# A change to a kernel

A Trainium2 kernel in raw Bass. Each change is traced through the code before it is run; then its result is given, and at the end why.

## The inputs

From the reference program:

~~~python
D_MODEL = 1024
BATCH = 1
SEQ = 512
DEPTH = 1
MIX_WIDTH = D_MODEL
GLA_HEADS = 4
GLA_DV = MIX_WIDTH // 2 // GLA_HEADS
GLA_DK = GLA_DV // 2
GLA_GATE_RANK = 16
GLA_GATE_NORM = 16.0
GLA_CHUNK = 64
SWA_HEAD_DIM = 64
SWA_Q_HEADS = MIX_WIDTH // 2 // SWA_HEAD_DIM
SWA_KV_HEADS = 2
SWA_BLOCK = 128
SWA_WINDOW = 128
REL_BUCKETS = 32
REL_MAX_DIST = 128
D_FF = 4 * D_MODEL
NORM_EPS = 1e-6
COL_SIZES = (
    GLA_HEADS * GLA_DK,
    GLA_HEADS * GLA_DK,
    GLA_HEADS * GLA_DV,
    GLA_HEADS * GLA_DV,
    2 * GLA_GATE_RANK,
    SWA_Q_HEADS * SWA_HEAD_DIM,
    SWA_KV_HEADS * SWA_HEAD_DIM,
    SWA_KV_HEADS * SWA_HEAD_DIM,
)
IN_COLS = int(sum(COL_SIZES))
SPLITS = [int(s) for s in np.cumsum(COL_SIZES)[:-1]]
DEPTH_2 = 2
HEAD_DIM = 64
Q_HEADS = 8
KV_HEADS = 2
GROUP = Q_HEADS // KV_HEADS
ATTN_WIDTH = Q_HEADS * HEAD_DIM
KV_WIDTH = KV_HEADS * HEAD_DIM
WINDOW = 128
BLOCK = 128
POOL_WIDTH = D_MODEL - ATTN_WIDTH
POOL_WINDOWS = (2, 4, 8, 16)
CONV_K = 31
def setup_inputs(seed=0):
    out = dict(first_inputs(seed))
    for name, value in second_inputs(seed + 1).items():
        if name != "x":
            out[name + "_2"] = value
    return out
def setup_inputs(seed=0):
    import zlib
    import numpy as np
    out = dict(_drawn_inputs(seed))
    spreads = {}
    factors = {'gla_norm': 2.888,
     'swa_sink': 64.0,
     'norm_mix_post': 2.937,
     'norm_mlp_pre': 10.244,
     'norm_mlp_post': 13.203,
     'a_sinks_2': 24.874,
     'c_dw_b_2': 15.511,
     'c_ln_b_2': 48.02,
     'pre_norm_2': 2.671,
     'post_norm_2': 11.351,
     'b_pool_scale_2': 3.141,
     'c_ln_g_2': 18.327}
    for name, (base, spread) in spreads.items():
        noise = np.random.default_rng([zlib.crc32(name.encode()), seed]).standard_normal(out[name].shape)
        drawn = base * np.exp(spread * noise) if base else spread * noise
        out[name] = __import__('jax').numpy.asarray(drawn.astype(out[name].dtype))
    for name, factor in factors.items():
        out[name] = (out[name] * factor).astype(out[name].dtype)
    return out
~~~

## The kernel

This version passes the check below. Parts that the changes do not touch are left out, as marked.

~~~python
import numpy as np
import concourse.bass as bass
from concourse import mybir
from contextlib import ExitStack
F32 = mybir.dt.float32
F32R = mybir.dt.float32r
I32 = mybir.dt.int32
ALU = mybir.AluOpType
ACT = mybir.ActivationFunctionType
AX = mybir.AxisListType
P = 128
TOK = 512
NBLK = TOK // P
D = 1024
KT = D // P
# ... lines 16 to 31 left out
PAIRED = 5
# ... lines 33 to 35 left out
DVE_TAPS = 18
ACT_TAPS = TAPS - DVE_TAPS
ADDS = ACT_TAPS - 1
TURN_TILES, TURN_CHUNKS = 4, 6
GATE_AT = (2, 5)
TURN_WORK = (((0, 0), (9, 1)), ((3, 2), (12, 3)), ((12, 4),), ((9, 5),))
TURN_AB = {0: 0, 1: 1, 3: 2, 4: 3}
# ... lines 43 to 45 left out
C_WIN, C_WOUT, C_UP0, C_DN0, C_UP1, C_DN1 = 0, 10, 14, 22, 30, 38
C_AIN, C_ABOUT, C_CAB, C_COUT, C_END = 46, 55, 59, 71, 75
E_WOUT, E_UP0, E_DN0, E_UP1, E_DN1 = 19, 27, 43, 51, 67
E_AIN, E_ABOUT, E_CAB, E_COUT = 75, 93, 101, 125
# ... lines 50 to 84 left out
class Chain:
    def __init__(self, eng, sem):
        self.eng, self.sem, self.n, self.reg, self.per = eng, sem, 0, None, 0
    def link(self, ins):
        self.n += 1
        ins.then_inc(self.sem, 1)
        self.eng.wait_ge(self.sem, self.n if self.reg is None else self.reg * self.per + self.n)
# ... lines 92 to 96 left out
def block_kernel(nc, a, out):
    ctx = ExitStack()
    with ctx:
# ... lines 100 to 112 left out
        resid = sb("resid", [P, KT, TOK])
        act_hi = sb("act_hi", [P, KT, TOK], F32R)
        act_lo = sb("act_lo", [P, KT, TOK], F32R)
        R = sb("R", [P, TOK])
# ... lines 117 to 133 left out
        o1 = m1("o1", [P, KT, TOK])
# ... lines 135 to 150 left out
        v1_tok = sA("v1_tok", [P, NBLK, P])
# ... lines 152 to 166 left out
        x_tok = at("x_tok", [P, NBLK, D], arena)
        relw = at("relw", [33, 8], arena + 4 * NBLK * D)
        hot = at("hot", [33, 512], arena + 4 * NBLK * D + 32)
        relF = at("relF", [8, 512], arena + 4 * NBLK * D + 32 + 2048)
        vec_rows = at("vec_rows", [V_N, P], arena + 4 * NBLK * D + 32 + 4096)
# ... lines 172 to 179 left out
        o2 = eA("o2", [P, KT, TOK])
# ... lines 181 to 184 left out
        v2_tok = eA("v2_tok", [P, NBLK, P])
# ... lines 186 to 196 left out
        pooled = eA("pooled", [P, 4, TOK])
        ty_e = at("ty_e", [P, 2, TOK], eA.pos[0])
        wcnt = at("wcnt", [P, 4, 16], eA.pos[0] + 4096)
        cA = arena_alloc(arena + 4 * KT * TOK)
        conv = cA("conv", [P, KT, TOK])
        gate = cA("gate", [P, KT, TOK])
        glu = cA("glu", [P, 2, CPAD + TOK])
        ab = cA("ab", [P, 2, TOK])
        taps = cA("taps", [P, KT, TAPS])
        tapw = cA("tapw", [P, TURN_TILES, TAPS + 1])
        prod = cA("prod", [P, 4, TOK])
        pacc = cA("pacc", [P, TOK])
# ... lines 209 to 215 stand in the diff
        psT = ctx.enter_context(nc.psum_tensor("psT", [P, 2, 512], F32))
        ps6 = ctx.enter_context(nc.psum_tensor("ps6", [P, 512], F32))
# ... lines 218 to 224 left out
        evac_done = sem("evac_done")
        x_in = [sem(f"x_in{b}") for b in range(NBLK)]
# ... lines 227 to 242 left out
        resid_done = sem("resid_done")
# ... lines 244 to 248 left out
        r_done = sem("r_done")
        ty_done = sem("ty_done")
# ... lines 251 to 268 left out
        o_done = sem("o_done")
# ... lines 270 to 309 left out
        ob_done = sem("ob_done")
        silu2_done = sem("silu2_done")
        taps_in = sem("taps_in")
        sig_done = sem("sig_done")
# ... lines 314 to 335 left out
        def kst(d, t):
            return o1[:, 2 * t + d, :].rearrange("p (b n) -> p b n", b=NBLK)
        def attention_unit(k, work):
# ... lines 339 to 342 left out
            return steps + work + ([("pv", k - 1)] if 1 <= k <= STEPS else [])
        def half_tiles(c):
            return [("tile", c, j, h) for j in range(2) for h in range(2)]
        def first_steps(c):
            return [("pair", c), ("evacuate", c, 0), ("evacuate", c, 1), ("split", c + 2),
                    ("evacuate", c + 1, 0), ("evacuate", c + 1, 1), ("split", c + 3),
                    ("tile", c + 2, 0), ("tile", c + 2, 1)]
        def mixer1_steps():
            steps = first_steps(0)
            steps += [("keys_values", 0), ("split", 4), ("tile", 3, 1)]
            k = 0
            for c in (4, 5, 6, 7, 8):
                for m, half in enumerate(half_tiles(c)[:2 if c == 8 else 4]):
                    work = [half]
                    if m == 0:
                        work.insert(0, ("split_hi", c + 1))
                    if m == 1:
                        work.insert(0, ("split_lo", c + 1))
                    if c in (6, 7) and m % 2:
                        work.append(("gla_values", 2 * (c - 6) + m // 2))
                    if 4 <= k <= 16:
                        if k >= 7 and k % 3 == 1:
                            work.append(("gla_keys", (k - 7) // 3))
                        if k <= 15:
                            work.append((("gla_gate", "gla_decay", "gla_scaled")[(k - 4) % 3], (k - 4) // 3))
                    steps += attention_unit(k, work)
                    k += 1
            rest = half_tiles(8)[2:] + half_tiles(9)
            steps += [("gla_dS", 0), rest[0], ("split_hi", 10), rest[1], ("split_lo", 10), ("gla_dS", 1), rest[2],
                      ("gla_A", 0), rest[3], ("gla_A", 1), ("gla_out", 0), rest[4],
                      ("gla_A", 2), ("gla_out", 1), ("gla_sum", 0), rest[5],
                      ("gla_A", 3), ("gla_out", 2), ("gla_sum", 1), ("attention_halves", 0),
                      ("gla_out", 3), ("gla_sum", 2)]
            return steps
        def mixer2_steps():
# ... lines 378 to 380 left out
            for c in (49, 50, 51, 52, 53):
                for m, half in enumerate(half_tiles(c)):
                    work = [half]
                    if m == 0:
                        work.insert(0, ("split_hi", c + 1))
                    if m == 1:
# ... lines 387 to 392 stand in the diff
            steps += [("split", 55), ("tile", 54, 0), ("tile", 54, 1), ("pool_out", 0)]
            return steps
        def window(layer, n):
            kbs = [b for b in (range(n - 1, n + 2) if layer == 0 else range(n - 1, n + 1)) if 0 <= b < NBLK]
# ... lines 397 to 399 left out
        QH, KH, KX, VT, VTOK, OO = (qs1, q2), (k1, k2), (k1x, k2x), (v1, v2), (v1_tok, v2_tok), (o1, o2)
# ... lines 401 to 405 left out
        def mixer_tile(c, j):
            if c < C_WOUT:
                e = 2 * c + j if c < 3 else (6 if c == 3 else 2 * c - 1 + j)
                return e, 2 + j if c == 1 else (0 if c == 3 else j)
# ... lines 410 to 417 stand in the diff
                sp.wait_ge(lo_done, c - 1)
            def load(slot, w, n0, rows0=0, width=CW):
                rows = w[rows0:rows0 + D, :].rearrange("(k p) n -> p k n", p=P)
                for kk in (slice(0, KT // 2), slice(KT // 2, KT)):
                    sp.dma_start(raw[:, slot, kk, 0:width], rows[:, kk, bass.ds(n0, width)])\
                      .then_inc(raw_ready[slot], 16)
            def load_plain(w, c0, n, n0=0):
                with sp.Fori(0, n // 2) as i:
                    for s in range(2):
                        wait_slot(i * 2 + (c0 + s))
                        load((c0 + s) % 2, w, i * (2 * CW) + (n0 + s * CW))
            w_in, w_out, w_up, w_down = a["w_in"][0], a["w_out"][0], a["w_up"][0], a["w_down"][0]
# ... lines 430 to 435 stand in the diff
                load_plain(w_up, cu, 8, half * FF // 2)
                with sp.Fori(0, 4) as i:
# ... lines 438 to 446 left out
            with sp.Fori(0, 2) as i:
                for s in range(TURN_CHUNKS):
                    slot = (C_CAB + s) % 2
                    wait_slot(i * TURN_CHUNKS + (C_CAB + s))
                    if s in GATE_AT:
                        load(slot, c_w_in, i * (2 * CW) + (2 * D + CW * GATE_AT.index(s)))
                        continue
                    for g in range(2):
                        sp.dma_start(raw[:, slot, :, g * P:(g + 1) * P],
                                     ab_cols[:, :, bass.ds(i * (TURN_TILES * P) + (g * D + TURN_AB[s] * P), P)])\
                          .then_inc(raw_ready[slot], 16)
            load_plain(a["c_w_out_2"][0], C_COUT, 4)
            for f in range(2 * NBLK):
                sp.wait_ge(fo_done[f % 2], f // 2 + 1)
                sp.dma_start(out[0, (f // 2) * P:(f // 2 + 1) * P, (f % 2) * 512:(f % 2 + 1) * 512],
                             o_tok[:, f, :]).then_inc(out_done, 16)
            sp.wait_ge(out_done, 16 * 2 * NBLK)
        @block.tensor
        def _(pe):
# ... lines 466 to 469 left out
            def w_tiles(slot, k, j):
                return w_hi[:, slot, k, j * P:(j + 1) * P], w_lo[:, slot, k, j * P:(j + 1) * P]
            def project(dst, slot, j):
                for k in range(KT):
                    last = mm3(dst, *w_tiles(slot, k, j), act_hi[:, k, :], act_lo[:, k, :], k == 0, k == KT - 1)
                last.then_inc(tile_done[j], 1)
            def project_pair(c, e, n, order=range(KT), between={}):
                if e:
                    pe.wait_ge(evac_done, e)
                order = list(order)
                def part(i, k, s):
                    if i == 0:
                        pe.wait_ge(lo_done, c + s + 1)
                    if s == 0 or i >= PAIRED:
                        pe.wait_ge(act_lo_done, 8 * n + i + 1)
                    for j in range(2):
                        last = mm3(acc[:, 2 * s + j, :], *w_tiles((c + s) % 2, k, j),
                                   act_hi[:, k, :], act_lo[:, k, :], i == 0, i == KT - 1)
# ... lines 488 to 498 stand in the diff
                for s in range(2):
                    pe.wait_ge(lo_done, c + (s + 1))
                    for j in range(2):
                        pe.wait_ge(evac_done, e + (2 * s + j - 3))
                        for i, k in enumerate(order):
# ... lines 504 to 507 left out
            for b in range(NBLK):
                pe.wait_ge(x_in[b], 16)
                for g in range(2):
                    m = 2 * b + g
                    if m >= 4:
                        pe.wait_ge(resid_done, m - 3)
                    for k in range(4):
                        last = pe.transpose(acc[:, m % 4, k * P:(k + 1) * P],
                                            x_tok[:, b, (4 * g + k) * P:(4 * g + k + 1) * P], ident[:, :])
# ... lines 517 to 523 left out
            def token_sums(n):
                pe.wait_ge(sqsum_done, 7 * (n + 1))
                pe.matmul(ps7[:, :], ones[:, :], sq_sum[:, :], start=True, stop=False)
                pe.wait_ge(sq_done, 8 * (n + 1))
                pe.matmul(ps7[:, :], ones[:, :], sq[:, 1, :], start=False, stop=True).then_inc(rsum_done, 1)
            last_in_bank = {}
            def mixer_tile_pe(c, j, half=None):
# ... lines 531 to 540 left out
                if bank in last_in_bank:
                    pe.wait_ge(evac_done, last_in_bank[bank] + 1)
# ... lines 543 to 553 left out
            def gla_sum(h):
                pe.wait_ge(ogsq_done, h + 1)
                if h >= 2:
                    pe.wait_ge(rr_done, h - 1)
                elif h == 0:
                    pe.wait_ge(kst_done, 4)
                else:
                    pe.wait_ge(o_done, 4)
                pe.matmul((ps6, ps7)[h % 2][:, :], ones[:, :], sq[:, h % 2, :], start=True, stop=True)\
                  .then_inc(ogsum_done, 1)
# ... lines 564 to 569 left out
            def ps7_free(layer, at):
# ... lines 571 to 573 left out
                if turns:
                    pe.wait_ge(o_done, turns)
# ... lines 576 to 579 left out
            def mixer_step_pe(layer, step, at):
                what, i = step[0], step[1]
                if what == "tile":
                    mixer_tile_pe(*step[1:])
# ... lines 584 to 591 stand in the diff
                        pe.wait_ge(bias1_in, 2 * 16)
                        for h in range(8):
                            if h >= 2:
# ... lines 595 to 597 left out
                    pe.wait_ge(evac_done, 6 if layer == 0 else E_AIN + 6)
                    pe.wait_ge(r_done, 1 if layer == 0 else 5)
                    for b in range(NBLK):
# ... lines 601 to 649 left out
                elif what == "gla_values":
                    pe.wait_ge(evac_done, mixer_tile(6 + i // 2, i % 2)[0] + 1)
                    ps7_free(layer, at)
                    for b in range(NBLK):
                        last = pe.transpose(ps7[:, b * P:(b + 1) * P], vaf[:, i % 2, b * P:(b + 1) * P], ident[:, :])
                    last.then_inc(vaT_done, 1)
                elif what == "gla_gate":
                    d, t = i % 2, i // 2
                    if i == 0:
                        pe.wait_ge(mix1_in, 16 * MIX1_LOADS)
                        pe.wait_ge(evac_done, 7)
# ... lines 661 to 663 left out
                elif what == "gla_keys":
                    pe.wait_ge(ks_done, i + 1)
                    ps6_free(layer, at)
                    for b in range(NBLK):
# ... lines 668 to 688 left out
                elif what == "gla_A":
# ... lines 690 to 693 left out
                    for d in range(2):
                        if i >= 1:
                            pe.wait_ge(Am_done, 2 * (i - 1) + d + 1)
                        for m in range(NBLK):
# ... lines 698 to 701 left out
                elif what == "gla_out":
# ... lines 703 to 707 left out
                    for m in range(NBLK):
# ... lines 709 to 720 left out
                elif what == "gla_sum":
                    gla_sum(i)
                elif what == "pool_out":
                    pe.wait_ge(mix2_in, 16 * MIX2_LOADS)
                    pe.wait_ge(o_done, 8)
                    pe.wait_ge(vtok_done, 2)
                    for g in range(4):
                        pe.wait_ge(pooled_done, g + 1)
                        dst = (ps6[:, :], ps7[:, :], psT[:, 0, :], psT[:, 1, :])[g]
                        pe.matmul(dst, pw[:, g, :], pooled[:, g, :], start=True, stop=True).then_inc(yb_ps, 1)
            for at, step in enumerate(STEPS_OF[0]):
                mixer_step_pe(0, step, at)
# ... lines 733 to 745 stand in the diff
                    with pe.Fori(0, 4) as i:
                        project_chunks(i * 2 + C_UP1, i * 4 + E_UP1)
                c0, e0 = (C_DN0, E_DN0) if half == 0 else (C_DN1, E_DN1)
                with pe.Fori(0, 2) as i:
                    for pair in range(2):
                        for kg in range(2):
                            pe.wait_ge(hlo_done, HID * half + 8 * (kg + 1))
                            pe.wait_ge(lo_done, i * 4 + (c0 + 2 * pair + kg + 1))
                            for j in range(2):
                                bank = 2 * pair + j
                                if kg == 0:
                                    pe.wait_ge(evac_done, i * 4 + (e0 + bank - 3))
# ... lines 758 to 761 left out
            token_sums(3)
# ... lines 763 to 765 left out
            project_pair(C_ABOUT, E_ABOUT, 4)
            project_chunks(C_ABOUT + 2, E_ABOUT + 4)
            token_sums(5)
            c_par = C_CAB
            pe.wait_ge(taps_in, 16)
            for k in range(KT):
# ... lines 772 to 779 stand in the diff
                pe.wait_ge(conv_step, k + 2)
                last = pe.matmul(ps6[:, :], ones[:, :], conv[:, k, :], start=k == 0, stop=k == KT - 1)
# ... lines 782 to 786 left out
            project_pair(C_COUT, E_COUT, 6)
            project_chunks(C_COUT + 2, E_COUT + 4)
            token_sums(8)
            for f in range(2 * NBLK):
                b, half = f // 2, f % 2
                pe.wait_ge(resid_done, 5 * KT if b else 4 * KT + 4 * (half + 1))
                if f >= 4:
                    pe.wait_ge(fo_done[f % 2], f // 2 - 1)
                for k in range(4):
                    last = pe.transpose(acc[:, f % 4, k * P:(k + 1) * P],
                                        resid[:, 4 * half + k, b * P:(b + 1) * P], ident[:, :])
                last.then_inc(fT_done, 1)
        @block.gpsimd
        def _(pool):
            chain = Chain(pool, pool_step)
            pool.memset(eps[:, :], EPS).then_inc(eps_set, 1)
            pool.wait_ge(eps_set, 1)
            chain.link(pool.memset(relw[32:33, :], -1e30))
# ... lines 805 to 824 left out
            def mixer_step_pool(layer, step):
# ... lines 826 to 833 left out
                elif what == "gla_scaled":
                    d, t = i % 2, i // 2
                    pool.wait_ge(evac_done, 11)
                    pool.wait_ge(eb_done, i + 1)
                    if d == 0:
                        pool.wait_ge(enb_done, i + 1)
                        pool.tensor_tensor(kint(d, t), ka[:, t, :], gx[:, :], ALU.mult).then_inc(kint_done, 1)
                    pool.wait_ge(ek_done, i + 1)
                    pool.tensor_tensor(bb[:, :], ka[:, t, :], gl[:, :], ALU.mult).then_inc(ks_done, 1)
                    if d == 1:
                        pool.wait_ge(ks_done, i + 1)
                        pool.tensor_tensor(kint(d, t), ka[:, t, :], gx[:, :], ALU.mult).then_inc(kint_done, 1)
# ... lines 846 to 849 left out
                elif what == "pool_window":
                    pool.wait_ge(evac_done, E_AIN + 2 * (5 + i // 2) + i % 2 + 1)
# ... lines 852 to 857 left out
                    for m in range(i + 1):
                        sh, lo = 1 << m, (2 << m) - 1
                        dst = wsum[:, m % 2, :]
                        chain.link(pool.tensor_tensor(dst[:, lo:], src[:, lo:], src[:, lo - sh:UPAD + TOK - sh], ALU.add))
                        src = dst
                    pool.tensor_tensor(src[:, UPAD:UPAD + 16], src[:, UPAD:UPAD + 16], wcnt[:, i, :], ALU.mult)\
# ... lines 864 to 876 left out
            with pool.Fori(0, 2) as i:
                def gated(t):
                    pool.wait_ge(sig_done, i * TURN_TILES + (t + 1))
                    pool.wait_ge(conv_step, i * TURN_TILES + (max(t - 1, 0) + 1))
                    pool.tensor_tensor(glu[:, t % 2, CPAD:], ab[:, 0, :], ab[:, 1, :], ALU.mult).then_inc(glu_done, 1)
                for t in range(TURN_TILES):
                    work = [(x * ADDS // DVE_TAPS + 1, TURN_AB[s]) for x, s in TURN_WORK[t] if s in TURN_AB]
                    for m in range(1, ACT_TAPS):
                        for x, tile in work:
# ... lines 886 to 893 left out
                        else:
                            pool.wait_ge(pacc_step, i * (TURN_TILES * ADDS) + (ADDS * (t + 1) + m - 1))
# ... lines 896 to 901 stand in the diff
            def exp_ln_tables():
                nc.scalar.preload_act_table_set("natural_log_exp_and_others")
            exp_ln_tables()
# ... lines 905 to 908 left out
            def split(c):
                slot = (c if isinstance(c, int) else c_par) % 2
                if isinstance(c, int):
                    act.wait_ge(raw_ready[slot], 32 * (c // 2 + 1))
                    if c >= 2:
                        act.wait_ge(tile_done[1], c - 1)
                else:
                    act.wait_ge(raw_ready[slot], c * 16 + 16 * (2 - slot))
                    act.wait_ge(tile_done[1], c - 1)
                if isinstance(c, int) and c == 3:
                    act.activation(w_hi[:, slot, :, 0:P], raw[:, slot, :, 0:P], ACT.Copy).then_inc(hi_done, 1)
                else:
                    act.activation(w_hi[:, slot, :, :], raw[:, slot, :, :], ACT.Copy).then_inc(hi_done, 1)
# ... lines 922 to 927 left out
            def token_scale(n, src=None):
                act.wait_ge(rsum_done, n + 1)
                chain.link(act.activation(R[:, :], ps7[:, :], ACT.Ln, bias=eps[:, 0:1], scale=1.0 / D))
                act.activation(R[:, :], R[:, :], ACT.Exp, scale=-0.5).then_inc(r_done, 1)
# ... lines 932 to 939 stand in the diff
            def halves(tensor, order, wait):
                for k in order:
                    wait(act, k)
                    act.activation(act_hi[:, k, :], tensor[:, k, :], ACT.Copy).then_inc(act_hi_done, 1)
            def mixer_step_act(layer, step):
                what, i = step[0], step[1]
                k = 16 * layer + i
                if what in ("split", "split_hi"):
                    split(i)
                elif what == "keys_values":
# ... lines 950 to 952 left out
                    act.wait_ge(evac_done, 6 if layer == 0 else E_AIN + 6)
# ... lines 954 to 956 left out
                    act.activation(VTOK[layer][:, :, :], ps7[:, :].rearrange("p (b n) -> p b n", b=NBLK), ACT.Copy)\
# ... lines 958 to 971 left out
                elif what == "turn":
                    o0 = o_tile(layer, 0)
                    act.wait_ge(oT_done, 4 * layer + i + 1)
                    act.activation(OO[layer][:, o0:o0 + 4, i * P:(i + 1) * P],
                                   ps7[:, :].rearrange("p (h n) -> p h n", h=4), ACT.Copy).then_inc(o_done, 1)
                elif what == "gla_values":
                    act.wait_ge(vaT_done, i + 1)
                    act.activation(va_tok[:, :, i * P:(i + 1) * P], ps7[:, :].rearrange("p (b n) -> p b n", b=NBLK),
                                   ACT.Copy).then_inc(vatok_done, 1)
                elif what == "gla_gate":
# ... lines 982 to 985 left out
                    chain.link(act.activation(gl[:, :], gx[:, :], ACT.Abs))
                    chain.link(act.activation(gl[:, :], gl[:, :], ACT.Exp, scale=-1.0))
# ... lines 988 to 997 left out
                elif what == "gla_keys":
                    act.wait_ge(kT_done, i + 1)
                    act.activation(kst(i % 2, i // 2), ps6[:, :].rearrange("p (b n) -> p b n", b=NBLK), ACT.Copy)\
                       .then_inc(kst_done, 1)
                elif what == "gla_out":
                    act.wait_ge(og_done, i + 1)
                    act.activation(o1[:, i, :], psT[:, i % 2, :], ACT.Copy).then_inc(og_out, 1)
                    act.wait_ge(og_out, i + 1)
                    if i >= 2:
                        act.wait_ge(ogsum_done, i - 1)
                    act.activation(sq[:, i % 2, :], o1[:, i, :], ACT.Square).then_inc(ogsq_done, 1)
# ... lines 1009 to 1028 stand in the diff
                if h >= 2:
# ... lines 1030 to 1035 stand in the diff
            boundary(0, V_PRE1)
            act.wait_ge(relf_ps, 1)
            act.activation(relF[:, :], ps6[0:8, :], ACT.Copy).then_inc(relf_sb, 1)
# ... lines 1039 to 1057 left out
            exp_ln_tables()
            halves(o1, (0, 1, 2, 3), lambda e, k: e.wait_ge(og_gated, k + 1))
            c_par = 0
            def plain_turns(c0, turns, last=True):
                nonlocal c_par
                c_par = c0 + 1
                with act.Fori(0, turns) as i:
                    for s in range(2):
                        c_par = c0 + s + 1
                        split(i * 2 + (c0 + s + 1))
            def squares_of_y(n, e, k0=0):
                for k in range(KT):
                    act.wait_ge(evac_done, e + k + 1)
                    square(n, k, y[:, k, :])
            def out_squares(n, c, e):
                for k in range(KT):
                    if k in (0, 2, 4) and c + 2 + k // 2 < C_END:
                        split(c + 2 + k // 2)
                    act.wait_ge(evac_done, e + k + 1)
                    square(n, k, y[:, k, :])
                if c + 5 < C_END:
                    split(c + 5)
            out_squares(1, C_WOUT, E_WOUT)
# ... lines 1081 to 1083 left out
            for half in range(2):
                cu, cd = (C_UP0, C_DN0) if half == 0 else (C_UP1, C_DN1)
                peeled = half == 0
                m0 = HID * half
                e_off = (E_UP0 if half == 0 else E_UP1 - HID)
                def up_tile(h_slot, idx, hid_ap, static_idx):
                    act.wait_ge(evac_done, idx + (e_off + 1))
# ... lines 1091 to 1097 left out
                if half == 0:
                    for s in range(2):
                        if s == 0:
                            split(cu + 2)
# ... lines 1102 to 1106 left out
                with act.Fori(0, 4 - first) as i:
                    for s in range(2):
                        c_par = cu + s + 1
                        split(i * 2 + (cu + 2 * first + s + 1))
# ... lines 1111 to 1115 left out
                else:
                    for p in range(4):
                        split(cd + 2 * p + 1)
                        split(cd + 2 * p + 2)
                        for j in range(2):
                            act.wait_ge(evac_done, E_DN1 + 2 * p + j + 1)
                            square(3, 2 * p + j, y[:, 2 * p + j, :])
                    split(C_AIN + 1)
# ... lines 1124 to 1141 left out
            with act.Fori(0, 2) as i:
                for t in range(TURN_TILES):
# ... lines 1144 to 1153 stand in the diff
                            act.wait_ge(glu_done, i * TURN_TILES + (t + 2))
                            act.wait_ge(tapw_done, i * 2 + 2)
# ... lines 1156 to 1161 left out
            act.wait_ge(evac_done, E_COUT)
            act.activation(gate[:, :, :], gate[:, :, :], ACT.Silu).then_inc(gsilu_done, 1)
            exp_ln_tables()
# ... lines 1165 to 1170 left out
            for k in range(KT):
# ... lines 1172 to 1174 left out
                if k >= 1:
                    act.wait_ge(yc_done, k)
# ... lines 1177 to 1182 stand in the diff
                act.wait_ge(fT_done, f + 1)
                act.activation(o_tok[:, f, :], acc[:, f % 4, :], ACT.Copy).then_inc(fo_done[0], 1)
        @block.vector
        def _(dve):
            chain = Chain(dve, dve_step)
            c_par = 0
            def split(c):
                slot = (c if isinstance(c, int) else c_par) % 2
                cols = slice(0, P) if isinstance(c, int) and c == 3 else slice(0, CW)
                dve.wait_ge(hi_done, c + 1)
                dve.tensor_tensor(w_lo[:, slot, :, cols], raw[:, slot, :, cols],
                                  w_hi[:, slot, :, cols].bitcast(F32), ALU.subtract).then_inc(lo_done, 1)
            def evac_scaled(c, j, bank, dst, rows=P):
                dve.wait_ge(tile_done[j], c + 1)
                dve.tensor_tensor(dst, acc[0:rows, bank, :], R[0:rows, :], ALU.mult).then_inc(evac_done, 1)
            def lo_of_scaled(n, k, gain):
                dve.wait_ge(act_hi_done, 8 * (0, 2, 3, 5)[n] + k + 1)
                dve.scalar_tensor_tensor(out=act_lo[:, k, :], in0=resid[:, k, :],
                                         scalar=vec[:, gain + k:gain + k + 1],
                                         in1=act_hi[:, k, :].bitcast(F32), op0=ALU.mult, op1=ALU.subtract)\
                   .then_inc(act_lo_done, 1)
            def boundary(n, post, gain, tmp):
# ... lines 1205 to 1212 stand in the diff
                        lo_of_scaled(n, k - 1, gain)
                if gain is not None:
                    lo_of_scaled(n, KT - 1, gain)
            def lower_halves(tensor, order, n, first):
                for m, k in enumerate(order):
                    dve.wait_ge(act_hi_done, 8 * n + first + m + 1)
                    dve.tensor_tensor(act_lo[:, k, :], tensor[:, k, :], act_hi[:, k, :].bitcast(F32), ALU.subtract)\
                       .then_inc(act_lo_done, 1)
            def mixer_tile_dve(c, j):
                e, bank = mixer_tile(c, j)
                if c == 0 and j == 0:
                    dve.wait_ge(r_done, 1)
                if c == C_AIN and j == 0:
                    dve.wait_ge(r_done, 5)
# ... lines 1227 to 1257 left out
            def mixer_step_dve(layer, step):
                what, i = step[0], step[1]
                k = 16 * layer + i
                if what in ("split", "split_lo"):
                    split(i)
# ... lines 1263 to 1265 left out
                elif what == "softmax":
# ... lines 1267 to 1277 left out
                    dve.scalar_tensor_tensor(out=lg[:, :, 1:1 + w], in0=acc[:, 2:4, 0:w], scalar=QSCALE,
                                             in1=BIAS[layer][:, 2 * hp:2 * hp + 2, b0:b0 + w],
                                             op0=ALU.mult, op1=ALU.add).then_inc(logits_done, 1)
# ... lines 1281 to 1283 left out
                    dve.tensor_scalar(sm[:, :, 1], sm[:, :, 0], -1.0, None, ALU.mult).then_inc(negmax_done, 1)
                elif what == "pv":
# ... lines 1286 to 1291 left out
                    dve.tensor_tensor(OQ[layer][:, i % 4, :].rearrange("p (j d) -> p j d", j=2),
                                      ps6[:, 0:P].rearrange("p (j d) -> p j d", j=2),
                                      sm[:, :, 3:4].to_broadcast([P, 2, 64]), ALU.mult).then_inc(oq_done, 1)
# ... lines 1295 to 1301 left out
                elif what == "gla_decay":
# ... lines 1303 to 1305 left out
                    chain.link(dve.scalar_tensor_tensor(out=gx[:, :], in0=gx[:, :], scalar=0.0, in1=gl[:, :],
# ... lines 1307 to 1311 left out
                    dve.tensor_tensor_scan(bb[:, rev], restart[:, :], gx[:, rev], 0.0, ALU.mult, ALU.add)\
# ... lines 1313 to 1319 left out
                elif what == "gla_scaled":
# ... lines 1321 to 1327 left out
                    dve.scalar_tensor_tensor(out=qdec(d, t), in0=qa[:, t, :], scalar=QSCALE, in1=eb[:, :],
                                             op0=ALU.mult, op1=ALU.mult).then_inc(qdec_done, 1)
                elif what == "gla_dS":
# ... lines 1331 to 1333 left out
                    for m in range(NCH - 1):
                        for d in range(2):
# ... lines 1336 to 1340 left out
                            else:
                                dve.wait_ge(S_done, count - 1)
                                ins = dve.scalar_tensor_tensor(out=S[:, i, d, to, :], in0=S[:, i, d, n, :],
                                                               scalar=decay[:, d, i, n:n + 1], in1=src,
                                                               op0=ALU.mult, op1=ALU.add)
                            ins.then_inc(S_done, 1)
                            count += 1
                elif what == "gla_A":
                    for d in range(2):
# ... lines 1350 to 1354 left out
                        mask = masks[:, d:d + 1, :].bitcast(I32).to_broadcast([P, NBLK, P])
                        dve.copy_predicated(Am[:, i % 2, d, :].rearrange("p (m c) -> p m c", c=P), mask,
                                            acc[:, 2 + d, :].rearrange("p (m c) -> p m c", c=P)).then_inc(Am_done, 1)
# ... lines 1358 to 1366 stand in the diff
                       .then_inc(pooled_done, 1)
                elif what == "attention_gate":
                    for h in range(4):
                        dve.wait_ge(silu2_done, h + 1)
                        if h == 0:
# ... lines 1372 to 1379 stand in the diff
                        src = (ps6[:, :], ps7[:, :], psT[:, 0, :], psT[:, 1, :])[g]
                        dve.scalar_tensor_tensor(out=o2[:, 4 + g, :], in0=src, scalar=vec[:, V_PSC + g:V_PSC + g + 1],
                                                 in1=gb2[:, g, :], op0=ALU.mult, op1=ALU.mult).then_inc(ob_done, 1)
                        if g >= 1:
                            lower_halves(o2, (3 + g,), 4, 3 + g)
                    lower_halves(o2, (7,), 4, 7)
            def gla_normed(h):
                dve.wait_ge(rr_done, h + 1)
                dve.tensor_tensor(o1[:, h, :], o1[:, h, :], (bb, eb)[h % 2][:, :], ALU.mult).then_inc(on_done, 1)
            def out_tiles(c, e):
                for k in range(KT):
                    if k in (0, 2, 4) and c + 2 + k // 2 < C_END:
                        split(c + 2 + k // 2)
                    dve.wait_ge(tile_done[k % 2], c + k // 2 + 1)
# ... lines 1394 to 1399 stand in the diff
                dve.tensor_copy(resid[:, 4 * g:4 * g + 4, b * P:(b + 1) * P],
                                acc[:, m % 4, :].rearrange("p (k n) -> p k n", k=4)).then_inc(resid_done, 1)
            dve.wait_ge(vec_done, 1)
# ... lines 1403 to 1410 stand in the diff
            gla_normed(2)
            gla_normed(3)
            for h in range(4):
# ... lines 1414 to 1416 left out
                dve.scalar_tensor_tensor(out=o1[:, h, :], in0=o1[:, h, :], scalar=vec[:, V_GN:V_GN + 1],
                                         in1=ga[:, h, :], op0=ALU.mult, op1=ALU.mult).then_inc(og_gated, 1)
                if h >= 1:
                    lower_halves(o1, (h - 1,), 1, 4 + h - 1)
            lower_halves(o1, (3,), 1, 7)
            out_tiles(C_WOUT, E_WOUT)
            boundary(1, V_POST1, V_PREM, ty)
            dve.wait_ge(r_done, 3)
            def up_tile(j, bank, c, e, m, hid_ap, ring_free):
# ... lines 1426 to 1428 left out
                dve.scalar_tensor_tensor(out=zt[:, j, :], in0=acc[:, bank, :], scalar=0.0, in1=R[:, :],
                                         op0=ALU.max, op1=ALU.mult).then_inc(evac_done, 1)
            for half in range(2):
                cu, cd = (C_UP0, C_DN0) if half == 0 else (C_UP1, C_DN1)
                eu, ed = (E_UP0, E_DN0) if half == 0 else (E_UP1, E_DN1)
                first = 1 if half == 0 else 0
                if half == 0:
                    split(cu + 2)
# ... lines 1437 to 1441 left out
                with dve.Fori(0, 4 - first) as i:
                    for s in range(2):
                        c_par = cu + s + 1
                        split(i * 2 + (cu + 2 * first + s + 1))
# ... lines 1446 to 1453 left out
                with dve.Fori(0, 2) as i:
                    for pair in range(2):
                        for kg in range(2):
                            c_par = cd + kg + 1
                            split(i * 4 + (cd + 2 * pair + kg + 1))
                        for j in range(2):
# ... lines 1460 to 1463 left out
                            if half == 0:
                                dve.tensor_scalar(yt, bank, 1.0, None, ALU.mult).then_inc(evac_done, 1)
                            else:
                                dve.tensor_tensor(yt, bank, yt, ALU.add).then_inc(evac_done, 1)
            split(C_AIN + 1)
# ... lines 1469 to 1472 left out
            boundary(3, V_POST2A, V_PRE2B, ty_c)
            dve.wait_ge(r_done, 7)
# ... lines 1475 to 1477 left out
            with dve.Fori(0, 2) as i:
                def chunk_out(s):
                    c = C_CAB + s
                    for j in range(2):
                        dve.wait_ge(tile_done[j], i * TURN_CHUNKS + (c + 1))
                        bank = acc[:, (2 * s + j) % 4:(2 * s + j) % 4 + 1, :]
                        R3 = R[:, :].rearrange("p (a n) -> p a n", a=1)
                        if s in TURN_AB:
                            if j == 0:
                                dve.wait_ge(glu_done, i * TURN_TILES + (TURN_AB[s] + 1))
                            dst = ab[:, j:j + 1, :]
                        else:
                            dst = gate[:, bass.ds(i * 4 + (2 * GATE_AT.index(s) + j), 1), :]
                        dve.tensor_tensor(dst, bank, R3, ALU.mult).then_inc(evac_done, 1)
# ... lines 1492 to 1496 left out
                for t in range(TURN_TILES):
                    vsteps = DVE_TAPS + 1
                    for m in range(DVE_TAPS):
# ... lines 1500 to 1506 stand in the diff
                            dve.wait_ge(tapw_done, i * 2 + 2)
                            dve.wait_ge(glu_done, i * TURN_TILES + (t + 2))
# ... lines 1509 to 1512 left out
                        if m == 0:
                            ins = dve.tensor_scalar(sums, src, tapw[:, t, 0:1], tapw[:, t, TAPS:TAPS + 1],
                                                    ALU.mult, ALU.add)
                        elif m == 1:
                            ins = dve.tensor_scalar(sums, src, tapw[:, t, 1:2], None, ALU.mult)
                        else:
                            ins = dve.scalar_tensor_tensor(out=sums, in0=src, scalar=tapw[:, t, m:m + 1], in1=sums,
                                                           op0=ALU.mult, op1=ALU.add)
# ... lines 1521 to 1531 left out
            dve.wait_ge(r_done, 8)
            dve.wait_ge(cen_done, KT)
            for k in range(KT + 2):
                if k < KT:
                    dve.tensor_tensor(conv[:, k, :], conv[:, k, :], R[:, :], ALU.mult).then_inc(cn_done, 1)
                if 1 <= k <= KT:
# ... lines 1538 to 1543 left out
                    dve.tensor_tensor(yc[:, m % 2, :], conv[:, m, :], gate[:, m, :], ALU.mult).then_inc(yc_done, 1)
# ... lines 1545 to 1550 left out
            dve.wait_ge(r_done, 9)
            boundary(4, V_POST2B, None, ty_c)
            for f in range(1, 2 * NBLK, 2):
# ... lines 1554 to 1576 left out
~~~

## The check

Each version is built for the chip and then run in the instruction-level simulator with its race detector on. The run must end, and the outputs must be finite and agree with the reference within bounds. A version can fail by a data race, a semaphore race, a deadlock, NaN or inf, wrong values, a read of memory that it has not written, or a refusal by the build. The simulator fills memory that was never written with NaN and refuses most reads of bytes that still belong to an earlier tile.

## Change 1, to the kernel above

~~~diff
--- before.py
+++ after.py
@@ -209,7 +209,7 @@
         vacc = cA("vacc", [P, 2, TOK])
         mu = cA("mu", [P, TOK])
         yc = cA("yc", [P, 2, TOK])
-        ty_c = cA("ty_c", [P, 2, TOK])
+        ty_c = cA("ty_c", [P, 4, TOK])
         tap_rows = at("tap_rows", [TAPS, D], cA.pos[0])
         o_tok = at("o_tok", [P, 2 * NBLK, 512], arena + 4 * KT * TOK)
         acc = ctx.enter_context(nc.psum_tensor("acc", [P, 4, 512], F32))
@@ -387,6 +387,8 @@
                         work.insert(0, ("split_lo", c + 1))
                     if c in (51, 52) and m % 2:
                         work.append(("pool_window", 2 * (c - 51) + m // 2))
+                    if k in (11, 13, 15, 19):
+                        work.append(("pooled", (11, 13, 15, 19).index(k)))
                     steps += attention_unit(k, work) if k < STEPS + 2 else work
                     k += 1
             steps += [("attention_gate", 0)]
@@ -410,8 +412,6 @@
             return E_AIN + 2 * (c - C_AIN) + j, 2 + j if c == C_AIN + 1 else j
         @block.sync
         def _(sp):
-            for b in range(NBLK):
-                sp.dma_start(x_tok[:, b, :], a["x"][0, b * P:(b + 1) * P, :]).then_inc(x_in[b], 16)
             def wait_slot(c):
                 if isinstance(c, int) and c < 2:
                     return
@@ -430,6 +430,9 @@
             for c, n0 in enumerate((QS, QS + CW, KS, ZA, QA, KA, VA, VA + CW, GA, GA + CW)):
                 wait_slot(c)
                 load(c % 2, w_in, n0, 0, P if n0 == ZA else CW)
+                if c == 0:
+                    for b in range(NBLK):
+                        sp.dma_start(x_tok[:, b, :], a["x"][0, b * P:(b + 1) * P, :]).then_inc(x_in[b], 16)
             load_plain(w_out, C_WOUT, 4)
             for half in range(2):
                 cu, cd = (C_UP0, C_DN0) if half == 0 else (C_UP1, C_DN1)
@@ -488,11 +491,11 @@
                         if i == KT - 1:
                             last.then_inc(tile_done[j], 1)
                 for i in range(PAIRED):
-                    if i in between:
-                        between[i]()
                     for s in range(2):
                         part(i, order[i], s)
                 for s in range(2):
+                    if s in between:
+                        between[s]()
                     for i in range(PAIRED, KT):
                         part(i, order[i], s)
             def project_chunks(c, e, order=range(KT)):
@@ -584,8 +587,7 @@
                 elif what == "pair":
                     if layer == 0:
                         pe.wait_ge(resid_done, KT)
-                    project_pair(i, (0, E_AIN)[layer], (0, 3)[layer])
-                    token_sums((0, 4)[layer])
+                    project_pair(i, (0, E_AIN)[layer], (0, 3)[layer], between={1: lambda: token_sums((0, 4)[layer])})
                     last_in_bank.update({0: (0, E_AIN)[layer], 1: (0, E_AIN)[layer] + 1})
                 elif what == "keys_values":
                     if layer == 0:
@@ -733,13 +735,12 @@
             order = (4, 5, 6, 7, 0, 1, 2, 3)
             c_par = 0
             pe.wait_ge(Am_done, 8)
-            project_pair(C_WOUT, E_WOUT, 1, order, {1: lambda: gla_sum(3)})
+            project_pair(C_WOUT, E_WOUT, 1, order, {0: lambda: gla_sum(3)})
             project_chunks(C_WOUT + 2, E_WOUT + 4, order)
             token_sums(1)
-            project_pair(C_UP0, E_UP0, 2)
+            project_pair(C_UP0, E_UP0, 2, between={1: lambda: token_sums(2)})
             for half in range(2):
                 if half == 0:
-                    token_sums(2)
                     with pe.Fori(0, 3) as i:
                         project_chunks(i * 2 + (C_UP0 + 2), i * 4 + (E_UP0 + 4))
                 else:
@@ -772,8 +773,7 @@
                 last = pe.transpose(ps6[:, k * TAPS:(k + 1) * TAPS], tap_rows[:, k * P:(k + 1) * P],
                                     ident[0:TAPS, 0:TAPS])
             last.then_inc(taps_ps, 1)
-            project_pair(C_CAB, E_CAB, 5)
-            token_sums(6)
+            project_pair(C_CAB, E_CAB, 5, between={1: lambda: token_sums(6)})
             with pe.Fori(0, TURN_CHUNKS - 1) as i:
                 project_chunks(i * 2 + (C_CAB + 2), i * 4 + (E_CAB + 4))
             for k in range(KT):
@@ -896,6 +896,11 @@
                             pool.tensor_tensor(pacc[:, :], pacc[:, :], prod[:, g % 4, :], ALU.add)\
                                 .then_inc(pacc_step, 1)
             sum_squares(8)
+            pool.wait_ge(r_done, 9)
+            for k in range(1, KT, 2):
+                if k >= 5:
+                    pool.wait_ge(resid_done, 4 * KT + k - 3)
+                pool.tensor_tensor(ty_c[:, 2 * (k // 2 % 2) + 1, :], y[:, k, :], R[:, :], ALU.mult).then_inc(ty_done, 1)
         @block.scalar
         def _(act):
             chain = Chain(act, act_step)
@@ -932,8 +937,8 @@
             def boundary(n, gain):
                 for k in range(KT):
                     act.wait_ge(resid_done, 8 * n + k + 1 if n else KT)
-                    if n == 0 and k < 2:
-                        split(k)
+                    if n == 0 and k == 1:
+                        split(1)
                     act.activation(act_hi[:, k, :], resid[:, k, :], ACT.Copy, scale=vec[:, gain + k:gain + k + 1])\
                        .then_inc(act_hi_done, 1)
                     square((0, 2, 4, 6)[n], k, resid[:, k, :])
@@ -1009,20 +1014,23 @@
                 elif what == "gla_sum":
                     head_scale(i)
                 elif what == "attention_halves":
+                    act.wait_ge(evac_done, E_WOUT)
+                    halves(o1, (4, 5), lambda e, k: e.wait_ge(o_done, 4))
                     split(11)
-                    act.wait_ge(evac_done, E_WOUT)
-                    halves(o1, (4, 5, 6, 7), lambda e, k: e.wait_ge(o_done, 4))
+                    halves(o1, (6, 7), lambda e, k: e.wait_ge(o_done, 4))
                 elif what == "attention_gate":
                     act.wait_ge(evac_done, E_AIN + 10)
                     for h in range(4):
                         act.activation(ga2[:, h, :], ga2[:, h, :], ACT.Silu).then_inc(silu2_done, 1)
                 elif what == "pool_out":
                     act.wait_ge(evac_done, E_ABOUT)
+                    halves(o2, (0, 1), lambda e, k: e.wait_ge(ob_done, k + 1))
+                    split(56)
+                    halves(o2, (2, 3), lambda e, k: e.wait_ge(ob_done, k + 1))
                     for h in range(4):
                         act.activation(gb2[:, h, :], gb2[:, h, :], ACT.Silu).then_inc(silu2_done, 1)
                     exp_ln_tables()
-                    split(56)
-                    halves(o2, range(KT), lambda e, k: e.wait_ge(ob_done, k + 1))
+                    halves(o2, (4, 5, 6, 7), lambda e, k: e.wait_ge(ob_done, k + 1))
             def head_scale(h):
                 rr = (bb, eb)[h % 2]
                 act.wait_ge(ogsum_done, h + 1)
@@ -1030,6 +1038,7 @@
                     act.wait_ge(on_done, h - 1)
                 chain.link(act.activation(rr[:, :], (ps6, ps7)[h % 2][:, :], ACT.Ln, bias=eps[:, 0:1], scale=1.0 / P))
                 act.activation(rr[:, :], rr[:, :], ACT.Exp, scale=-0.5).then_inc(rr_done, 1)
+            split(0)
             act.wait_ge(vec_ps, 1)
             act.activation(vec[:, :], ps7[:, 0:V_N], ACT.Copy).then_inc(vec_done, 1)
             act.wait_ge(vec_done, 1)
@@ -1144,10 +1153,10 @@
                     work = [(x * ACT_TAPS // DVE_TAPS, s) for x, s in TURN_WORK[t]]
                     for m in range(ACT_TAPS):
                         for x, s in work:
-                            if m == x:
-                                if s in TURN_AB:
-                                    act.wait_ge(evac_done, i * (2 * TURN_CHUNKS) + (E_CAB + 2 * s + 2))
-                                    act.activation(ab[:, 1, :], ab[:, 1, :], ACT.Sigmoid).then_inc(sig_done, 1)
+                            if m == x and s in TURN_AB:
+                                act.wait_ge(evac_done, i * (2 * TURN_CHUNKS) + (E_CAB + 2 * s + 2))
+                                act.activation(ab[:, 1, :], ab[:, 1, :], ACT.Sigmoid).then_inc(sig_done, 1)
+                            if m == x + 2:
                                 c_par = C_CAB + s + 2
                                 split(i * TURN_CHUNKS + (C_CAB + s + 2))
                         if m == 0:
@@ -1177,6 +1186,7 @@
                     act.activation(act_hi[:, k - 1, :], yc[:, (k - 1) % 2, :], ACT.Copy).then_inc(act_hi_done, 1)
             act.wait_ge(yc_done, KT)
             act.activation(act_hi[:, KT - 1, :], yc[:, (KT - 1) % 2, :], ACT.Copy).then_inc(act_hi_done, 1)
+            exp_ln_tables()
             out_squares(8, C_COUT, E_COUT)
             token_scale(8)
             for f in range(0, 2 * NBLK, 2):
@@ -1205,8 +1215,12 @@
                 for k in range(KT):
                     if k == 0:
                         dve.wait_ge(r_done, 2 * n)
-                    chain.link(dve.tensor_tensor(tmp[:, k % 2, :], y[:, k, :], R[:, :], ALU.mult))
-                    dve.scalar_tensor_tensor(out=resid[:, k, :], in0=tmp[:, k % 2, :],
+                    slot = k % 2 if n < 4 else k % 4
+                    if n == 4 and k % 2:
+                        dve.wait_ge(ty_done, k // 2 + 1)
+                    else:
+                        chain.link(dve.tensor_tensor(tmp[:, slot, :], y[:, k, :], R[:, :], ALU.mult))
+                    dve.scalar_tensor_tensor(out=resid[:, k, :], in0=tmp[:, slot, :],
                                              scalar=vec[:, post + k:post + k + 1], in1=resid[:, k, :],
                                              op0=ALU.mult, op1=ALU.add).then_inc(resid_done, 1)
                     if gain is not None and k >= 1:
@@ -1358,9 +1372,10 @@
                 elif what == "gla_sum" and i >= 1:
                     gla_normed(i - 1)
                 elif what == "attention_halves":
+                    lower_halves(o1, (4, 5), 1, 0)
                     split(11)
-                    lower_halves(o1, (4, 5, 6, 7), 1, 0)
-                elif what == "pool_window":
+                    lower_halves(o1, (6, 7), 1, 2)
+                elif what == "pooled":
                     dve.wait_ge(wsum_done, i + 1)
                     dve.scalar_tensor_tensor(out=pooled[:, i, :], in0=wsum[:, i % 2, UPAD:], scalar=1.0 / POOLW[i],
                                              in1=uu[:, i, UPAD:], op0=ALU.mult, op1=ALU.subtract)\
@@ -1372,8 +1387,9 @@
                             dve.wait_ge(o_done, 8)
                         dve.tensor_tensor(o2[:, h, :], o2[:, h, :], ga2[:, h, :], ALU.mult).then_inc(ob_done, 1)
                 elif what == "pool_out":
+                    lower_halves(o2, (0, 1), 4, 0)
                     split(56)
-                    lower_halves(o2, range(4), 4, 0)
+                    lower_halves(o2, (2, 3), 4, 2)
                     for g in range(4):
                         dve.wait_ge(silu2_done, 5 + g)
                         dve.wait_ge(yb_ps, g + 1)
@@ -1394,6 +1410,7 @@
                     dve.tensor_copy(y[:, k, :], acc[:, k % 4, :]).then_inc(evac_done, 1)
                 if c + 5 < C_END:
                     split(c + 5)
+            split(0)
             for m in range(2 * NBLK):
                 b, g = m // 2, m % 2
                 dve.wait_ge(xT_done, m + 1)
@@ -1403,8 +1420,8 @@
             dve.wait_ge(resid_done, KT)
             for k in range(KT - 1):
                 lo_of_scaled(0, k, V_PRE1)
-                if k < 2:
-                    split(k)
+                if k == 1:
+                    split(1)
             lo_of_scaled(0, KT - 1, V_PRE1)
             for step in STEPS_OF[0]:
                 mixer_step_dve(0, step)
@@ -1500,7 +1517,7 @@
                         for x, s in TURN_WORK[t]:
                             if m == x:
                                 chunk_out(s)
-                            if m == x + 3:
+                            if m == x + 5:
                                 c_par = C_CAB + s + 2
                                 split(i * TURN_CHUNKS + (C_CAB + s + 2))
                         if m == 0:
~~~

### Trace

1. The hunks, in order.
   - `ty_c` goes from 2 to 4 slots of `TOK` fp32. That is 4096 bytes more per partition, and `tap_rows` at `cA.pos[0]` moves with it.
   - `mixer2_steps` gains ("pooled", 0..3) at k 11, 13, 15, 19.
   - The sync queue issues the `x_tok` loads after weight chunk 0.
   - `project_pair` calls `between` after the first PAIRED loop, keyed by s.
   - The `token_sums` calls of 0, 4, 2 and 6 go into the pairs (ps7). `gla_sum(3)` gets key 0.
   - The Pool engine computes the odd `ty_c` products and increments `ty_done`.
   - Scalar: `split(0)` is earlier, the halves are reordered around `split(11)` and `split(56)`, the turn splits come at x + 2, and a table preload is added.
   - Vector: `boundary(4)` takes slots k % 4, "pooled" replaces "pool_window", the halves are reordered, `split(0)` is earlier, and the turn splits come at x + 5.

2. `ty_c`. Space: the arena's end is set by lines left out, so the total cannot be formed; growth is 4 KiB. `tap_rows` starts at the new `cA.pos[0]`, after `ty_c`, so it does not overlap it.

3. "pooled" steps. The start of k is left out. With k = 0 at c = 49, c = 51 covers k 8 to 11 and c = 52 covers 12 to 15. `pool_window` 0..3 then falls at k 9, 11, 13, 15.
   - Vector runs "pooled" 0 at k 11, behind window 1 in the list but on another engine. It waits `wsum_done` ≥ 1, from window 0 at k 9.
   - If window 1 waits `pooled_done` ≥ 1 (its waits are in the lines left out), Vector reaches that at k 11 with no need of window 1.
   - Index 3 runs at k 19, the last unit, before `pool_out` waits `pooled_done` 4. No cycle appears in the printed lines.

4. The `x_tok` order on the sync queue. `wait_slot(0)` returns at once and `load(0, ...)` needs no compute, so the x loads are reached. `wait_slot(c)` for c = 1 also returns at once; c = 2 comes later. `pe.wait_ge(x_in[b], 16)` still guards each block by its own semaphore. This is sound.

5. Early `split(0)`. Scalar waits `raw_ready[0]` ≥ 32, the two half loads of 16 each, then writes `w_hi` slot 0 and sets `hi_done` 1. Vector waits `hi_done` ≥ 1 and writes `w_lo`, `lo_done` 1. Chunk 1 follows as the second on both engines, so the counts stay in chunk order. Neither split needs x, so the transposes only start later.

6. `between` in the first pair (C = 0, n = 0), key 1. Could `token_sums(0)` block something it needs?
   - It waits `sqsum_done` 7 and `sq_done` 8. Scalar produces squares in `boundary(0)`, where the printed waits are `resid_done` and `raw_ready`. `square` itself is in lines left out.
   - `act_lo_done` up to 8 comes from Vector's `lo_of_scaled`, which waits only `act_hi_done`.
   - ps7 is another bank from `acc`, so `start=True` there clears no bit of the open groups in `acc`. The Trainium skill's PSUM page limits that clearing to the written bank and quadrants.
   - No cycle is printed here.

7. `between` in the C_WOUT pair, the one case where the callback carries work that the operands may depend on. The call is `project_pair(C_WOUT, E_WOUT, 1, order, {0: lambda: gla_sum(3)})` with `order = (4, 5, 6, 7, 0, 1, 2, 3)` and `PAIRED = 5`. The new code runs `for i in range(PAIRED)` in full before `between[0]()`.
   - Waits with s = 0 are `pe.wait_ge(act_lo_done, 8 * n + i + 1)`, so i = 0 needs 9, i = 1 needs 10, i = 2 needs 11, i = 3 needs 12, i = 4 needs 13.
   - Increments: `boundary(0)` on Vector gives 8 in total. "attention_halves" gives `lower_halves(o1, (4, 5), 1, 0)` and `lower_halves(o1, (6, 7), 1, 2)`, reaching 12. Parts i = 0 to 3 pass.

8. Who makes the thirteenth increment? It is the first of the `lower_halves(o1, (h - 1,), 1, 4 + h - 1)` calls, at h = 1, for o1 tile 0. On Vector's queue it stands after `gla_normed(2)`, `gla_normed(3)` and the `og_gated` products of h = 0 and 1. It also waits `act_hi_done` 13, set by `halves(o1, (0, 1, 2, 3), ... og_gated, k + 1)`, which needs the first `og_gated`, also behind `gla_normed(3)`.
   - `gla_normed(3)` begins with `dve.wait_ge(rr_done, h + 1)`, that is `rr_done` ≥ 4.
   - `rr_done` is incremented once per `head_scale(h)`; the fourth is `head_scale(3)`, which begins with `act.wait_ge(ogsum_done, h + 1)`, that is 4.
   - `ogsum_done` is incremented only at the end of `gla_sum(h)`. The first mixer's steps list ("gla_sum", 0), 1 and 2, so the count is 3 on arrival at the pair.

9. Could another call supply the fourth `ogsum_done`? Between the step loop and the pair the PE code is `order`, `c_par`, `pe.wait_ge(Am_done, 8)` and the pair itself; no `gla_sum(3)` stands there. In the old code key 1 fired at the top of i = 1, when the PE had waited only for `act_lo_done` 9, already reachable. In the new code it stands behind the wait for 13. The loop is closed: PE at i = 4 waits `act_lo_done` 13; Vector at `gla_normed(3)` waits `rr_done` 4; Scalar waits `ogsum_done` 4; and that increment is behind the PE's own wait on the same queue. A semaphore wait holds the PE's sequence, and its reorder window only pulls LDWEIGHTS ahead of MATMULs, so nothing gets `gla_sum(3)` past it. It happens on every schedule.

10. The remaining places, briefly.
   - In "attention_halves" on Scalar, `act_hi` tiles 4 and 5 are written after `evac_done` ≥ E_WOUT, which now stands before `split(11)`. Vector follows with the same order, counts 9 and 10, then `hi_done` 12.
   - In layer 2's `pool_out`, o2 tiles 0 to 3 need `ob_done` 1 to 4 from "attention_gate", so their move ahead of the Silu is free of the later `ob_done`.
   - The Pool products read `R` after `r_done` 9. Slot 2 * (k // 2 % 2) + 1 gives 1, 3, 1, 3; Vector's odd slot k % 4 gives 1, 3, 1, 3 and waits `ty_done` 1..4. Reuse at k = 5 waits `resid_done` 34, which covers residual tile 1 of the last boundary. Consistent.
   - The turn splits move later by two or three steps; Scalar and Vector keep the same chunk order. Largest x + 2 is 14 and x + 5 is 17, within the 18 Vector taps; Scalar's x is scaled by `ACT_TAPS // DVE_TAPS`, and `TAPS` is left out. All of this lies after the stop in step 9.

11. Weighing. The cycle in steps 7 to 9 is certain and lies in the first mixer's output projection, ahead of the layer 2, convolution and final-boundary edits. The earlier edits show no race in the printed lines. The forecast is that the run stops with the PE, Vector and Scalar queues waiting on one another. The remaining doubt is the unseen arena total.

Verdict before the run: it deadlocks (chance of passing: 3 in 100).

### Result

The version deadlocked.

~~~text
DeadlockException: Deadlock detected!
simulate(): machine quiescent with 30 timeline(s) still parked — deadlock:
  core 0 I-1785: parked on SemWait { wait: SyncWait { sync_type: semaphore, id: 129, ant_name: Some("act_lo_done"), wait_mode: sem_ge_imm, wait_value: Some(13), wait_reg: None }, receive_overhead_ns: 29 }
  core 0 I-4359: parked on SemWait { wait: SyncWait { sync_type: semaphore, id: 130, ant_name: Some("sq_done"), wait_mode: sem_ge_imm, wait_value: Some(9), wait_reg: None }, receive_overhead_ns: 8 }
  core 0 I-5265: parked on SemWait { wait: SyncWait { sync_type: semaphore, id: 179, ant_name: Some("ogsum_done"), wait_mode: sem_ge_imm, wait_value: Some(4), wait_reg: None }, receive_overhead_ns: 4 }
  core 0 I-6826: parked on SemWait { wait: SyncWait { sync_type: semaphore, id: 180, ant_name: Some("rr_done"), wait_mode: sem_ge_imm, wait_value: Some(4), wait_reg: None }, receive_overhead_ns: 7 }
~~~

## Trying a fix

Step 9 found this: the PE's `act_lo_done` 13, Vector's `rr_done` 4 and Scalar's `ogsum_done` 4 close its loop; `sq_done` 9 stalls behind it. The fourth head sum must precede part i = 4. Issuing it before the pair leaves the new s-keyed hook intact.

~~~diff
--- before.py
+++ after.py
@@ -736,5 +736,6 @@
             c_par = 0
             pe.wait_ge(Am_done, 8)
-            project_pair(C_WOUT, E_WOUT, 1, order, {0: lambda: gla_sum(3)})
+            gla_sum(3)
+            project_pair(C_WOUT, E_WOUT, 1, order)
             project_chunks(C_WOUT + 2, E_WOUT + 4, order)
             token_sums(1)
~~~

`gla_sum(3)` needs `ogsq_done` 4 and `rr_done` 2, both produced from mixer steps without the output projection, so `ogsum_done` 4 and then `act_lo_done` 13 become reachable. No count or allocation changes. The build reached simulation, which eases the arena doubt. The remaining risk is a fault hidden later: the four-slot `ty_c` with moved `tap_rows`, the delayed `pooled` steps, or the turn splits. Their printed counts agree, so passing is likely. Chance of passing: 87 in 100.

The patched version passed the check.

The pass confirms that `gla_sum(3)` ahead of the pair frees the cycle, and that the arena fits; it was not run on a chip. The patch cures the fault but orders more than the rule needs: parts i = 0 to 3, which the change had put ahead of the sum, now queue behind its waits. In the kernel before the change only part i = 0 stood ahead of them. The token-sum hooks keep their late place. No other printed callback needs mending. That `sq_done` 9 "stalls behind it" rests on left-out lines. No hunk was tested alone.

## Why change 1 failed

The deciding rule comes from the code: a wait may not precede, on its own queue, the only work that leads to its increment. Before the change the call stood at the top of i = 1, ahead of any wait that needed its result. The Trainium skill's TensorE page allows only LDWEIGHTS to be pulled ahead, so a chip would hang too (not run).

The trace in hindsight. Steps 7 to 9 decided it, and three of the four waits that the message prints match them; `sq_done` 9 was not named. That `head_scale(3)` is called in left-out Scalar lines was assumed; the message bears it out.

Step 7 is false in "`boundary(0)` on Vector gives 8": Vector never calls that; its own loop plus one `lo_of_scaled(0, KT - 1, V_PRE1)` gives 7 + 1 = 8.

Step 9 is inexact in "had waited only for `act_lo_done` 9": the PE had also waited for `evac_done` 19 and for `lo_done` 11 and 12, none of which needs the fourth head sum.

Step 10 is false in "later by two or three steps": it is two on both engines, x to x + 2 and x + 3 to x + 5. "Largest x + 2 is 14" is false for Scalar, whose x is scaled; with 31 taps it is 12 * 13 // 18 + 2 = 10.

The pass of the patched version settles, for the check, the arena total and the unseen waits of step 3.

To carry over. When a callback on an in-order queue is moved past a loop of waits, recompute the largest count those waits demand and trace whether its last increment depends on the callback's own output.
